# A change to a kernel

A Trainium2 kernel in raw Bass. Each change is traced through the code before it is run; then its result is given, and at the end why.

## The inputs

From the reference program:

~~~python
D_MODEL = 1024
BATCH = 1
SEQ = 512
DEPTH = 1
HEAD_DIM = D_MODEL // 16
N_FOX_HEADS = 4
N_DIL_HEADS = 4
N_CONV_GROUPS = 4
N_POOL_GROUPS = 4
D_FOX = N_FOX_HEADS * HEAD_DIM
D_DIL = N_DIL_HEADS * HEAD_DIM
D_CONV = N_CONV_GROUPS * HEAD_DIM
D_POOL = N_POOL_GROUPS * HEAD_DIM
D_MIX = D_FOX + D_DIL + D_CONV + D_POOL
POOL_GROUP = D_POOL // N_POOL_GROUPS
IN_SIZES = (D_FOX, D_FOX, D_FOX, D_DIL, D_DIL, D_DIL, D_CONV, D_CONV, D_CONV, D_POOL, N_FOX_HEADS)
D_IN = sum(IN_SIZES)
Q_BLOCK = 128
DILATION_PATTERNS = ((128, 1), (512, 4), (2048, 16))
CONV_WIDTH = 3
POOL_WINDOWS = (2, 4, 8, 16)
N_EXPERTS = 16
N_EXPERT_GROUPS = 4
EXPERTS_PER_GROUP = N_EXPERTS // N_EXPERT_GROUPS
TOP_K = 2
D_EXPERT = D_MODEL // 2
ALPHA = (2 * DEPTH) ** 0.25
BETA = (8 * DEPTH) ** -0.25
LN_EPS = 1e-5
kernel_name = 'hybrid_fox_dilated_conv_pool_grouped_moe'
_drawn_inputs = setup_inputs
def setup_inputs(seed: int = 0) -> dict:
    key = jax.random.key(seed)
    ks = jax.random.split(key, 17)
    f32 = jnp.float32
    nrm = lambda k, shape: jax.random.normal(k, shape, f32)
    return {
        'x': nrm(ks[0], (BATCH, SEQ, D_MODEL)),
        'w_in': nrm(ks[1], (DEPTH, D_MODEL, D_IN)) * D_MODEL ** -0.5,
        'b_f': 2.0 + 0.1 * nrm(ks[2], (DEPTH, N_FOX_HEADS)),
        'conv_w': nrm(ks[3], (DEPTH, CONV_WIDTH, D_CONV)) * CONV_WIDTH ** -0.5,
        'pool_w': nrm(ks[4], (DEPTH, N_POOL_GROUPS, POOL_GROUP, POOL_GROUP)) * POOL_GROUP ** -0.5,
        'pool_scale': 1.0 + 0.02 * nrm(ks[5], (DEPTH, D_POOL)),
        'w_o': nrm(ks[6], (DEPTH, D_MIX, D_MODEL)) * (D_MIX ** -0.5 * BETA),
        'ln1_g': 1.0 + 0.02 * nrm(ks[7], (DEPTH, D_MODEL)),
        'ln1_b': 0.02 * nrm(ks[8], (DEPTH, D_MODEL)),
        'w_router': nrm(ks[9], (D_MODEL, N_EXPERTS)) * D_MODEL ** -0.5,
        'router_bias': 0.01 * nrm(ks[10], (N_EXPERTS,)),
        'w_gate': nrm(ks[11], (DEPTH, N_EXPERTS, D_MODEL, D_EXPERT)) * D_MODEL ** -0.5,
        'w_up': nrm(ks[12], (DEPTH, N_EXPERTS, D_MODEL, D_EXPERT)) * D_MODEL ** -0.5,
        'w_down': nrm(ks[13], (DEPTH, N_EXPERTS, D_EXPERT, D_MODEL)) * (D_EXPERT ** -0.5 * BETA),
        'ln2_g': 1.0 + 0.02 * nrm(ks[14], (DEPTH, D_MODEL)),
        'ln2_b': 0.02 * nrm(ks[15], (DEPTH, D_MODEL)),
    }
def setup_inputs(seed=0):
    import zlib
    import numpy as np
    out = dict(_drawn_inputs(seed))
    spreads = {}
    factors = {'b_f': 26.32, 'pool_scale': 4.196, 'ln2_g': 8.275, 'ln2_b': 8.237}
    for name, (base, spread) in spreads.items():
        noise = np.random.default_rng([zlib.crc32(name.encode()), seed]).standard_normal(out[name].shape)
        drawn = base * np.exp(spread * noise) if base else spread * noise
        out[name] = __import__('jax').numpy.asarray(drawn.astype(out[name].dtype))
    for name, factor in factors.items():
        out[name] = (out[name] * factor).astype(out[name].dtype)
    return out
~~~

## The kernel

This version passes the check below. Parts that the changes do not touch are left out, as marked.

~~~python
from contextlib import ExitStack
import numpy as np
import concourse.bass as bass
from concourse import mybir
F32 = mybir.dt.float32
F32R = mybir.dt.float32r
BF16 = mybir.dt.bfloat16
I32 = mybir.dt.int32
U32 = mybir.dt.uint32
ALU = mybir.AluOpType
ACT = mybir.ActivationFunctionType
AX = mybir.AxisListType
P = 128
S = 512
D = 1024
NT = S // P
NC = D // P
HD = D // 16
GW = 4 * HD
NH = 8
E = 16
EG = 4
F = D // 2
NF = F // P
CAP = 96
# ... lines 26 to 32 left out
EPS = 1e-5
NEG = -1e30
OFF = [P * (i * (i + 1) // 2) for i in range(NT)]
PROBS = P * (NT * (NT + 1) // 2)
# ... lines 37 to 42 left out
UNITS = UNITS0 + [u for f in FILL for u in f] + [("pool", 0), ("pool", 1)]
# ... lines 44 to 49 left out
def unit_count(n):
    return sum(unit_engine(m) == unit_engine(n) for m in range(n + 1))
def unit_no(u):
    return NX + UNITS.index(u)
PIECES = [u for u in UNITS if u[0] != "pool"]
NPIECE = 4
MIX_ORDER = [0, 1, 2, 4, 5, 6, 7, 3]
def last_unit_of(k):
    name = PIECES[k][0]
    return unit_no((name, 1)) if name in ("fv", "dv") else unit_no(PIECES[k])
def piece_of(ap, k):
    name, half = PIECES[k]
# ... lines 62 to 67 left out
C_LOW = C_POOL + 34
C_ROW = C_LOW + 16
C_TOK = C_ROW + 2 * E
NCONST = C_TOK + 1 + NT
# ... lines 72 to 82 left out
        for half in range(2):
# ... lines 84 to 93 left out
    return c, selectors, np.broadcast_to(np.arange(EROWS, dtype=np.float32), (P, EROWS)).copy()
def build(nc, x, w_in, b_f, conv_w, pool_w, pool_scale, w_o, ln1_g, ln1_b, w_router, router_bias,
          w_gate, w_up, w_down, ln2_g, ln2_b, consts, selectors, slot_numbers, out):
    x1_rows = nc.dram_tensor("x1_rows", [S, D], F32, kind="Internal").ap()
# ... lines 98 to 106 left out
    x1_rows_v = x1_rows.rearrange("(t p) d -> t p d", p=P)
    with ExitStack() as ctx:
        start = {}
        def sb(name, shape, dt=F32):
            region = ctx.enter_context(nc.sbuf_tensor(name, shape, dt))
            start[name] = nc.sbuf_base - 4 * int(np.prod(shape[1:]))
            return region
        def rounded(name, region, first, n):
            return nc.alloc_sbuf_tensor_at(name, [P, n], F32R, offset=start[region] + 4 * first)
        def sem(name):
            return ctx.enter_context(nc.semaphore(name))
        WREG = NC * F
# ... lines 119 to 121 left out
        heads_region = sb("heads_region", [P, NH * S])
        v_region = sb("v_region", [P, 2 * NT * GW])
        probs_region = sb("probs_region", [P, 4 * PROBS])
# ... lines 125 to 128 left out
        cst = sb("cst", [P, NCONST])
        small = sb("small", [P, 1492])
        gate_w = [wbuf[:, 3 * b * WREG:(3 * b + 1) * WREG].rearrange("p (c n) -> p c n", c=NC) for b in range(2)]
# ... lines 132 to 138 left out
        o_w = wbuf[:, 3 * WREG:5 * WREG].rearrange("p (c n) -> p c n", c=NC)
# ... lines 140 to 159 left out
        mix_H = rounded("mix_H", "heads_region", 0, NC * S)[:, :].rearrange("p (c s) -> p c s", c=NC)
        mix_L = rounded("mix_L", "mix_region", 0, NC * S)[:, :].rearrange("p (c s) -> p c s", c=NC)
        o_L = low_w[:, 3 * WREG:5 * WREG].rearrange("p (c n) -> p c n", c=NC)
        o_H0 = rounded("o_H0", "wbuf", 5 * WREG, WREG)
        o_H1 = [rounded(f"o_H1_{c}", *place, 512) for c, place in enumerate(
            [("local_region", 512 * c) for c in range(4)]
# ... lines 166 to 171 stand in the diff
        y_sb = mix_region[:, 0:D]
        slots = cbc_region[:, 0:CAP]
        onehot = [cbc_region[:, CAP + b * 2 * CAP:CAP + (b + 1) * 2 * CAP].bitcast(BF16)
                  .rearrange("p (t s) -> p t s", t=NT) for b in range(2)]
        act_g = local_region[:, 2 * NC * CAP:2 * NC * CAP + F]
# ... lines 177 to 184 stand in the diff
        first_gate_L = [down_H[k].rearrange("p (c n) -> p c n", c=2) for k in range(4)]
        xL = [rounded(f"xL{b}", *place, NC * CAP)[:, :].rearrange("p (c s) -> p c s", c=NC)
              for b, place in enumerate([("osb_region", 0), ("cst", C_TRI)])]
        hL = rounded("hL", "cst", C_TRI + NC * CAP, NF * CAP)
        gate_L = [low_w[:, 3 * b * WREG:(3 * b + 1) * WREG].rearrange("p (c n) -> p c n", c=NC) for b in range(2)]
        up_L = [low_w[:, (3 * b + 1) * WREG:(3 * b + 2) * WREG].rearrange("p (c n) -> p c n", c=NC)
# ... lines 191 to 229 left out
        devsq = piece(NT)
        lnv = piece(NT)
        r0 = piece(NT)
        nwt = piece(4)
        rstd = piece(NT)
        nmr = piece(NT)
        sg = piece(64)
        sel = piece(64)
        rank = piece(64)
        inpair = piece(64)
        chosen = piece(64)
        first = piece(64)
        tmp64 = piece(64)
        posm = piece(64)
        gscore = piece(16)
        grank = piece(16)
        gates = piece(2 * NT)
        gsum = piece(NT)
        yrow_f = piece(2 * NT)
        yrow = piece(2 * NT).bitcast(U32)
# ... lines 250 to 259 left out
        bank = [ctx.enter_context(nc.psum_tensor(f"bank{b}", [P, 512], F32)) for b in range(8)]
# ... lines 261 to 267 left out
        g_bank, u_bank, xg_bank, y_bank, idx_bank, h_bank = bank[0], bank[1], bank[2:4], bank[4:6], bank[6], bank[7]
# ... lines 269 to 271 left out
        poolw_in, ln1_in, ln2_in, slots_in, wo_in = (sem("poolw_in"), sem("ln1_in"), sem("ln2_in"), sem("slots_in"),
                                                     sem("wo_in"))
        block_in = [sem(f"block_in_{b}") for b in BLOCKS]
        gate_in = [sem(f"gate_in{b}") for b in range(2)]
# ... lines 276 to 279 left out
        unit_full, unit_act, unit_dve = sem("unit_full"), sem("unit_act"), sem("unit_dve")
# ... lines 281 to 288 left out
        wo_full, wo_free = sem("wo_full"), sem("wo_free")
        mean_ready, rsq_ready, x1p_ready = sem("mean_ready"), sem("rsq_ready"), sem("x1p_ready")
        x1_out = [sem(f"x1_out{t}") for t in range(NT)]
        mix_high, mix_low, o_high, o_low = sem("mix_high"), sem("mix_low"), sem("o_high"), sem("o_low")
        x1t_full, x1t_act = sem("x1t_full"), sem("x1t_act")
        logit_full, esig_ready, chosen_ready, count_full = (sem("logit_full"), sem("esig_ready"),
                                                            sem("chosen_ready"), sem("count_full"))
        tok_ready, yrow_ready, most_ready, ax_ready, ax_last = (sem("tok_ready"), sem("yrow_ready"), sem("most_ready"),
                                                                sem("ax_ready"), sem("ax_last"))
        onehot_ready, idx_full, idx_ready = sem("onehot_ready"), sem("idx_full"), sem("idx_ready")
        rows_in = [sem(f"rows_in{b}") for b in range(2)]
        xg_full, xh_ready, xl_ready = sem("xg_full"), sem("xh_ready"), sem("xl_ready")
        gate_high, gate_low, up_high, up_low, up_low_last, down_high, down_low = (
            sem("gate_high"), sem("gate_low"), sem("up_high"), sem("up_low"), sem("up_low_last"), sem("down_high"),
# ... lines 303 to 308 stand in the diff
                                                "u_full", "h", "y_full", "y", "out", "gate_in", "up_in", "down_in",
                                                "dve", "slots")}
# ... lines 311 to 318 left out
        gathers_begun = sem("gathers_begun")
        def unit_emptied(eng, n):
            eng.wait_ge(unit_act if unit_engine(n) == "act" else unit_dve, unit_count(n))
# ... lines 322 to 327 left out
        def more_chunks(eng, body, after=None):
# ... lines 329 to 339 left out
        def _(sp):
# ... lines 341 to 373 left out
            sp.dma_start(o_w, w_o_v).then_inc(wo_in, 16)
            sp.wait_ge(pool_ready, 2)
            sp.dma_start(ln_gb[:, 0, :], ln1_g.broadcast_to([P, D])).then_inc(ln1_in, 16)
            sp.dma_start(ln_gb[:, 1, :], ln1_b.broadcast_to([P, D])).then_inc(ln1_in, 16)
# ... lines 378 to 380 left out
            sp.dma_start(gate_w[0].rearrange("p c n -> p (c n)"), w_gate_v[0]).then_inc(gate_in[0], 16)
            sp.dma_start(up_w[0].rearrange("p c n -> p (c n)"), w_up_v[0]).then_inc(up_in[0], 16)
            sp.dma_start(down_w[0], w_down_v[0]).then_inc(down_in[0], 16)
            sp.wait_ge(wo_full, 1)
            sp.dma_start(slots, slot_numbers[:, 0:CAP]).then_inc(slots_in, 16)
            sp.wait_ge(wo_full, NT)
# ... lines 387 to 395 stand in the diff
                sp.wait_ge(x1_out[t], 16)
# ... lines 397 to 407 stand in the diff
            sp.dma_start(ln_gb[:, 1, :], ln2_b.broadcast_to([P, D])).then_inc(ln2_in, 16)
# ... lines 409 to 415 stand in the diff
                    sp.wait_ge(g_full, e + 2)
                    sp.dma_start(gate_w[1 - b].rearrange("p c n -> p (c n)"),
                                 w_gate_v[bass.ds(e + 3, 1)].rearrange("e p n -> p (e n)"))\
                        .then_inc(gate_in[1 - b], 16)
# ... lines 420 to 426 left out
            def more(e, j, n):
                sp.dma_start(slots, slot_numbers[:, bass.ds(j * CAP, CAP)]).then_inc(m_step["slots"], 16)
                sp.dma_start(gate_w[0].rearrange("p c n -> p (c n)"),
                             w_gate_v[bass.ds(e, 1)].rearrange("e p n -> p (e n)")).then_inc(m_step["gate_in"], 16)
# ... lines 431 to 437 left out
            sp.wait_ge(y_out, 16 * (E + 1))
            more_chunks(sp, more, lambda: sp.wait_ge(m_step["out"], 16 * E * (CHUNKS - 1)))
# ... lines 440 to 451 left out
        def _(pe):
# ... lines 453 to 476 left out
            def project(u):
# ... lines 478 to 481 left out
                if name in ("fv", "dv"):
# ... lines 483 to 486 left out
                    for j in range(2):
                        t = 2 * half + j
                        tile = o[:, j * GW:(j + 1) * GW]
                        for c in range(NC):
                            high = in_H(k + c // 4)[:, c % 4, :]
# ... lines 492 to 575 left out
            def turn_pair(m):
                pe.wait_ge(head_dve, 2 * m + 2)
                if m:
                    pe.wait_ge(pair_act, m)
                else:
                    pe.wait_ge(cum_act, 6)
                for t in range(NT):
                    mm = nc.tensor.transpose(misc_bank[:, t * P:(t + 1) * P], osb[m % 2][:, t, :], ident)
                mm.then_inc(pair_full, 1)
            for h in range(NH):
# ... lines 586 to 593 left out
                if h and h % 2 == 0:
                    turn_pair(h // 2 - 1)
            pe.wait_ge(poolw_in, 64)
            for c in range(2):
                pe.wait_ge(pool_ready, c + 1)
                o = start_unit(unit_no(("pool", c)))
# ... lines 600 to 618 stand in the diff
                        nc.tensor.matmul(bank[t][:, :], part[:, c, t * P:(t + 1) * P], o_H[half][c],
                                         start=(k == 0 and part is mix_H), stop=False)
                pe.wait_ge(o_low, 4 * half + 4)
                for k, c in enumerate(MIX_ORDER):
                    mm = nc.tensor.matmul(bank[t][:, :], mix_H[:, c, t * P:(t + 1) * P],
                                          o_L[:, c, half * 512:(half + 1) * 512], start=False, stop=(k == NC - 1))
                mm.then_inc(wo_full, 1)
            def turn_x1(t):
                for half in range(2):
# ... lines 628 to 632 left out
                    mm.then_inc(x1t_full, 1)
# ... lines 634 to 682 left out
            def times_high(o, b, w, high_ready, e):
                for c in range(NC):
                    if c % 2 == 0:
                        pe.wait_ge(high_ready, e * 4 + c // 2 + 1)
                    nc.tensor.matmul(o[0:CAP, :], xH[b][:, c, :], w[:, c, :], start=(c == 0), stop=False)
                    nc.tensor.matmul(o[0:CAP, :], xL[b][:, c, :], w[:, c, :], start=False, stop=False)
            def times_low(o, b, w, c, stop=False):
                return nc.tensor.matmul(o[0:CAP, :], xH[b][:, c, :], w, start=False, stop=stop)
# ... lines 691 to 707 left out
            pe.wait_ge(rows_in[0], 16)
# ... lines 709 to 712 left out
            for c in range(NC):
                pe.wait_ge(gate_low, c // 2 + 1)
                mm = times_low(g_bank, 0, first_gate_L[c // 2][:, c % 2, :], c, c == NC - 1)
            mm.then_inc(g_full, 1)
            find_rows(2, 0)
            def expert(e, i, b, ahead):
# ... lines 719 to 731 stand in the diff
                if ahead >= 1:
                    pe.wait_ge(xh_ready, e + 2)
                    pe.wait_ge(xl_ready, e + 2)
                    times_high(g_bank, 1 - b, gate_H, gate_high, e + 1)
                pe.wait_ge(h_ready, e + 1)
                turn_h().then_inc(turned_h, 1)
                if ahead >= 1:
                    for c in range(NC):
                        if c % 2 == 0:
                            pe.wait_ge(gate_low, e * 4 + c // 2 + 5)
# ... lines 742 to 776 left out
        def _(dve):
            steps = [0]
            def done(ins):
                steps[0] += 1
                ins.then_inc(dve_step, 1)
                dve.wait_ge(dve_step, steps[0])
# ... lines 783 to 849 left out
            def empty_turned(h):
                for i in range(3):
                    dve.wait_ge(turn_full, NT * h + i + 1)
                    if h >= 2:
                        dve.wait_ge(head_full, h - 1)
                    nc.vector.tensor_copy(probsT[h % 2][:, OFF[i]:OFF[i + 1]],
                                          turn_bank[i % 2][:, 0:(i + 1) * P]).then_inc(turn_dve, 1)
            def convolve(u):
# ... lines 858 to 860 left out
                if name == "ch":
# ... lines 862 to 867 left out
                    dve.wait_ge(unit_dve, unit_count(n))
# ... lines 869 to 889 left out
            def split_mix(c):
                dve.wait_ge(mix_high, MIX_ORDER.index(c) + 1)
                nc.vector.tensor_tensor(mix_L[:, c, :], mixT[:, c, :], mix_H[:, c, :].bitcast(F32),
                                        ALU.subtract).then_inc(mix_low, 1)
            def split_out(half, k):
                cols = slice(half * 512, (half + 1) * 512)
                dve.wait_ge(o_high, 4 * half + k + 1)
                for c in (2 * k, 2 * k + 1):
# ... lines 898 to 922 stand in the diff
                cols = slice(half * 512, (half + 1) * 512)
                dve.wait_ge(wo_full, NT * half + t + 1)
                dve.wait_ge(x_in[t], 32)
                nc.vector.scalar_tensor_tensor(out=x_sb[:, t, cols], in0=x_sb[:, t, cols], scalar=ALPHA,
                                               in1=bank[t][:, :], op0=ALU.mult, op1=ALU.add,
                                               accum_out=rowsum[:, 2 * t + half:2 * t + half + 1])\
                    .then_inc(wo_free, 1)
            def first_norm(t):
                dve.wait_ge(wo_free, NT + t + 1)
                nc.vector.tensor_scalar(nmean[:, t:t + 1], rowsum[:, 2 * t:2 * t + 1], rowsum[:, 2 * t + 1:2 * t + 2],
                                        -1.0 / D, ALU.add, ALU.mult).then_inc(mean_ready, 1)
# ... lines 934 to 941 left out
                for half in range(2):
                    c = slice(4 * half, 4 * half + 4)
                    nc.vector.scalar_tensor_tensor(out=x1p(t, half), in0=contraction_order(tmp)[:, c, :],
                                                   scalar=rstd[:, t:t + 1],
                                                   in1=contraction_order(ln_gb[:, 1, :])[:, c, :],
                                                   op0=ALU.mult, op1=ALU.add).then_inc(x1p_ready, 1)
# ... lines 948 to 968 left out
            def by_group(ap):
                return ap.rearrange("p (g e) -> p g e", e=4)
# ... lines 971 to 981 left out
            best = grank.unsqueeze(2).broadcast_to([P, 16, 4])
# ... lines 983 to 992 left out
            def number_rows(e, b):
                dve.wait_ge(idx_full, e + 1)
                nc.vector.tensor_copy(idx[b][0:CAP, :], idx_bank[0:CAP, 0:1]).then_inc(idx_ready, 1)
            def split_gates(e, b):
                for k in range(4):
                    c = slice(2 * k, 2 * k + 2)
                    dve.wait_ge(gate_high, e * 4 + k + 1)
                    nc.vector.tensor_tensor(gate_L[b][:, c, :], gate_w[b][:, c, :], gate_H[:, c, :].bitcast(F32),
                                            ALU.subtract).then_inc(gate_low, 1)
            def split_ups(e, b):
                for k in range(3):
                    c = slice(2 * k, 2 * k + 2)
                    dve.wait_ge(up_high, e * 4 + k + 1)
                    nc.vector.tensor_tensor(up_L[b][:, c, :], up_w[b][:, c, :], up_H[:, c, :].bitcast(F32),
                                            ALU.subtract).then_inc(up_low, 1)
            def split_rows(e, b):
                dve.wait_ge(xh_ready, e + 1)
                for k in range(2):
                    c = slice(4 * k, 4 * k + 4)
                    ins = nc.vector.tensor_tensor(xL[b][:, c, :], xg_bank[k][:, 0:4 * CAP]
                                                  .rearrange("p (c s) -> p c s", c=4),
                                                  xH[b][:, c, :].bitcast(F32), ALU.subtract)
# ... lines 1015 to 1017 left out
                mark_slots(b, onehot[b]).then_inc(onehot_ready, 1)
            for b in range(2):
# ... lines 1020 to 1030 stand in the diff
            number_rows(2, 0)
            base = steps[0]
            PER = 2
            def silu_up(step, n, g, src):
                nc.vector.tensor_scalar(g, g, 1.0, None, ALU.add).then_inc(step, 1)
                dve.wait_ge(step, n + 1)
                nc.vector.reciprocal(g, g).then_inc(step, 1)
                dve.wait_ge(step, n + 2)
                return nc.vector.tensor_tensor(g, src, g, ALU.mult)
# ... lines 1040 to 1044 left out
            def expert(e, i, b, ahead):
# ... lines 1046 to 1051 left out
                dve.wait_ge(u_full, e + 1)
                dve.wait_ge(silu_ready, e + 1)
                nc.vector.tensor_tensor(gates_silu, u_bank[0:CAP, :], gates_silu, ALU.mult).then_inc(h_ready, 1)
# ... lines 1055 to 1057 left out
                nc.vector.tensor_tensor(hL[:, :], h_bank[:, 0:NF * CAP], hH[:, :].bitcast(F32), ALU.subtract)\
                    .then_inc(hl_ready, 1)
                if ahead >= 1:
                    split_ups(e + 1, 1 - b)
                    silu(e + 1)
            experts(dve, expert)
            steps[0] = base + PER * E
            done(nc.vector.tensor_scalar(tmp64, rank, 0.5, None, ALU.is_lt))
            done(nc.vector.tensor_tensor(by_group(first), by_group(tmp64), best, ALU.mult))
            by_tile = lambda ap: ap.rearrange("p (t e) -> p t e", e=E)
            done(nc.vector.tensor_tensor(tmp64, sg, chosen, ALU.mult))
            done(nc.vector.tensor_reduce(gsum, by_tile(tmp64), AX.X, ALU.add))
            done(nc.vector.reciprocal(gsum, gsum))
            done(nc.vector.tensor_scalar(inpair, posm, CAP - 0.5, None, ALU.is_gt))
            done(nc.vector.tensor_tensor(by_tile(inpair), by_tile(inpair),
                                         cst[:, C_ROW + E:C_ROW + 2 * E].unsqueeze(1).broadcast_to([P, NT, E]),
                                         ALU.mult))
            done(nc.vector.tensor_tensor(inpair, inpair, posm, ALU.add))
            done(nc.vector.tensor_tensor(by_tile(inpair), by_tile(inpair),
                                         cst[:, C_ROW:C_ROW + E].unsqueeze(1).broadcast_to([P, NT, E]), ALU.add))
            for k in range(2):
                if k == 1:
                    done(nc.vector.tensor_tensor(first, chosen, first, ALU.subtract))
                done(nc.vector.tensor_tensor(tmp64, sg, first, ALU.mult))
                done(nc.vector.tensor_reduce(gates[:, NT * k:NT * k + NT], by_tile(tmp64), AX.X, ALU.add))
                done(nc.vector.tensor_tensor(gates[:, NT * k:NT * k + NT], gates[:, NT * k:NT * k + NT], gsum,
                                             ALU.mult))
                done(nc.vector.tensor_tensor(tmp64, inpair, first, ALU.mult))
                done(nc.vector.tensor_reduce(yrow_f[:, NT * k:NT * k + NT], by_tile(tmp64), AX.X, ALU.add))
            nc.vector.tensor_copy(yrow, yrow_f).then_inc(yrow_ready, 1)
            def more(e, j, n):
                dve.wait_ge(m_step["slots"], n * 16)
                mark_slots(e, onehot[0]).then_inc(m_step["onehot"], 1)
                dve.wait_ge(m_step["idx_full"], n)
                nc.vector.tensor_copy(idx[0][0:CAP, :], idx_bank[0:CAP, 0:1]).then_inc(m_step["idx"], 1)
                dve.wait_ge(m_step["xg_full"], n)
# ... lines 1094 to 1099 left out
                dve.wait_ge(m_step["u_full"], n)
                dve.wait_ge(m_step["dve"], n * 3)
                nc.vector.tensor_tensor(more_hT, u_bank[:, 0:NF * CAP], more_g, ALU.mult).then_inc(m_step["h"], 1)
# ... lines 1103 to 1106 left out
            dve.wait_ge(y_out, 16 * (E + 1))
            more_chunks(dve, more)
            def add_rows(t):
# ... lines 1110 to 1116 left out
                nc.vector.tensor_scalar(nmean[:, t:t + 1], rowsum[:, t:t + 1], -1.0 / D, None,
                                        ALU.mult).then_inc(fin_mean, 1)
# ... lines 1119 to 1149 left out
        def _(act):
            nc.scalar.preload_act_table_set("natural_log_exp_and_others")
            steps = [0]
            def done(ins):
                steps[0] += 1
                ins.then_inc(act_step, 1)
                act.wait_ge(act_step, steps[0])
# ... lines 1157 to 1172 left out
            def empty_unit(u):
                name, half = u
                n = unit_no(u)
                src = unit_bank[n % 2][:, :]
                act.wait_ge(unit_full, n + 1)
                if name in ("fq", "dq"):
                    ins = nc.scalar.mul(qkT[:, 4 * "fd".index(name[0]) + half, :], src, HD ** -0.5)
                elif name in ("fk", "dk"):
                    ins = nc.scalar.copy(qkT[:, 4 * "fd".index(name[0]) + 2 + half, :], src)
                elif name == "cc":
                    if half:
                        unit_emptied(act, unit_no(("cb", 0)))
                    ins = nc.scalar.copy(conv_c, src)
                elif name == "pu":
                    act.wait_ge(pads_ready, 1)
                    ins = nc.scalar.copy(pool_u[half][:, 16:528], src)
                else:
                    act.wait_ge(chan_in, 16 * 8)
                    ins = nc.scalar.mul(mixT[:, 6 + half, :], src, pool_s[:, half:half + 1])
                ins.then_inc(unit_act, 1)
# ... lines 1193 to 1217 left out
            def split_mix(c):
                if c in (4, 5):
                    unit_emptied(act, unit_no(("cb", c - 4)))
                act.wait_ge(pair_act, 3)
                nc.scalar.copy(mix_H[:, c, :], mixT[:, c, :]).then_inc(mix_high, 1)
            def split_out(half, k):
                for c in (2 * k, 2 * k + 1):
                    ins = nc.scalar.copy(o_H[half][c], o_w[:, c, half * 512:(half + 1) * 512])
                ins.then_inc(o_high, 1)
            for h in range(NH):
# ... lines 1228 to 1236 left out
                for k in range(2 * NPIECE + 2 * h, min(2 * NPIECE + 2 * h + 2, len(PIECES))):
                    split_high(k)
                for u in FILL[h]:
# ... lines 1240 to 1247 stand in the diff
                nc.scalar.copy(probsT[h % 2][:, OFF[3]:OFF[3] + NT * P], turn_bank[1][:, :]).then_inc(turn_act, 1)
                if h and h % 2 == 0:
# ... lines 1250 to 1263 stand in the diff
                split_out(1, k)
            def rsqrt(t, src, junk, signal):
                done(nc.scalar.activation(junk, src, ACT.Square, bias=nmean[:, t:t + 1],
                                          accum_out=devsq[:, t:t + 1]))
                done(nc.scalar.activation(lnv[:, t:t + 1], devsq[:, t:t + 1], ACT.Ln, bias=eps, scale=1.0 / D))
                nc.scalar.activation(r0[:, t:t + 1], lnv[:, t:t + 1], ACT.Exp, scale=-0.5).then_inc(signal, 1)
            def empty_x1(t):
                for half in range(2):
# ... lines 1272 to 1282 stand in the diff
                                    x1p(NT - 1, half), ALPHA)
# ... lines 1284 to 1294 stand in the diff
                    ins = nc.scalar.copy(xH[b][:, 4 * k:4 * k + 4, :], xg_bank[k][:, 0:4 * CAP]
                                         .rearrange("p (c s) -> p c s", c=4))
                ins.then_inc(xh_ready, 1)
# ... lines 1298 to 1304 stand in the diff
            def expert(e, i, b, ahead):
                if ahead >= 1:
                    split_rows(e + 1, 1 - b)
                    split_quarters(e + 1, gate_in[1 - b], i * 16 + 16 * (b + 1), gate_w[1 - b], gate_H, gate_high)
                act.wait_ge(down_in[b], i * 16 + 16)
                for c in range(NF):
                    nc.scalar.copy(down_H[c], down_w[b][:, c, :]).then_inc(down_high, 1)
                act.wait_ge(turned_h, e + 1)
                nc.scalar.copy(hH[:, :], h_bank[:, 0:NF * CAP]).then_inc(hh_ready, 1)
# ... lines 1314 to 1334 left out
        def _(pool):
            steps = [0]
            def done(ins):
                steps[0] += 1
                ins.then_inc(pool_step, 1)
                pool.wait_ge(pool_step, steps[0])
# ... lines 1341 to 1362 left out
            low, high = slice(0, 64), slice(64, P)
            for c in range(2):
                pool.wait_ge(unit_act, unit_count(unit_no(("pu", c))))
# ... lines 1366 to 1382 left out
            def wait_apart(signal, value):
                pool.wait_ge(signal, value)
                pool.sem_inc(gathers_begun, 1)
# ... lines 1386 to 1388 left out
            for t in range(NT - 1):
                pool.wait_ge(x1p_ready, 2 * t + 2)
                for half in range(2):
# ... lines 1392 to 1401 stand in the diff
            gather(xg[0][0:CAP, :], x1_rows, idx[0][0:CAP, :], rows_in[0])
            def split_last_ups(e, b):
                c = slice(NC - 2, NC)
                pool.wait_ge(up_high, e * 4 + 4)
                nc.gpsimd.tensor_tensor(up_L[b][:, c, :], up_w[b][:, c, :], up_H[:, c, :].bitcast(F32),
                                        ALU.subtract).then_inc(up_low_last, 1)
            split_last_ups(0, 0)
            def expert(e, i, b, ahead):
                for c in range(NF):
                    if c == 2 and ahead >= 3:
                        wait_apart(idx_ready, e + 4)
# ... lines 1413 to 1415 left out
                    nc.gpsimd.tensor_tensor(down_L[b][:, c, :], down_w[b][:, c, :], down_H[c].bitcast(F32),
                                            ALU.subtract).then_inc(down_low, 1)
# ... lines 1418 to 1424 left out
            pool.wait_ge(y_out, 16 * (E + 1))
            peak_rows = more_chunks(pool, more)
            pool.wait_ge(yrow_ready, 1)
# ... lines 1428 to 1455 left out
~~~

## The check

Each version is built for the chip and then run in the instruction-level simulator with its race detector on. The run must end, and the outputs must be finite and agree with the reference within bounds. A version can fail by a data race, a semaphore race, a deadlock, NaN or inf, wrong values, a read of memory that it has not written, or a refusal by the build. The simulator fills memory that was never written with NaN and refuses most reads of bytes that still belong to an earlier tile. The race detector takes semaphore waits and drains, with what follows from them, as order. Queue order serves between TensorE's matmuls and transposes, except in the row-tile case below; on another engine it does not order a compute instruction's write after an earlier compute instruction's read, whatever the distance. It also counts as data races, when nothing orders them, two engines on one PSUM bank and 32-partition quadrant, reads included; two matmuls from different row tiles of one tiling mode into one bank and quadrant; and two Pool instructions in which different Q7 cores both read or both write the same 16 partitions, the cores being counted from each operand's start partition. A wait on an engine's compute instruction covers its earlier compute instructions. Most reads of SBUF or PSUM bytes last written under another tensor's name are refused, padding included.

## Change 1, to the kernel above

~~~diff
--- before.py
+++ after.py
@@ -166,6 +166,8 @@
             + [("cst", C_TRI), ("cst", C_TRI + 512), ("cbc_region", 512), ("probs_region", WREG)])]
         o_H = [[o_H0[:, 512 * c:512 * (c + 1)] for c in range(NC)], [w[:, :] for w in o_H1]]
         def x1p(t, half):
+            if t == NT - 1:
+                return v_region[:, 512 * half:512 * (half + 1)].rearrange("p (c q) -> p c q", c=4)
             return o_w[:, 2 * t + half, 0:512].rearrange("p (c q) -> p c q", c=4)
         x1T = probs_region[:, 0:NC * S].rearrange("p (c s) -> p c s", c=NC)
         xg = [v_region[:, b * D:(b + 1) * D] for b in range(2)]
@@ -177,8 +179,8 @@
         xH = [rounded(f"xH{b}", "local_region", b * NC * CAP, NC * CAP)[:, :].rearrange("p (c s) -> p c s", c=NC)
               for b in range(2)]
         hH = rounded("hH", "cbc_region", 5 * CAP, NF * CAP)
-        gate_H = rounded("gate_H", "probs_region", 0, WREG)[:, :].rearrange("p (c n) -> p c n", c=NC)
-        up_H = rounded("up_H", "heads_region", 0, WREG)[:, :].rearrange("p (c n) -> p c n", c=NC)
+        gate_H = rounded("gate_H", "heads_region", 0, WREG)[:, :].rearrange("p (c n) -> p c n", c=NC)
+        up_H = rounded("up_H", "probs_region", 0, WREG)[:, :].rearrange("p (c n) -> p c n", c=NC)
         down_H012 = rounded("down_H012", "mix_region", D, 3 * D)
         down_H3 = rounded("down_H3", "probs_region", WREG, D)
         down_H = [down_H012[:, c * D:(c + 1) * D] for c in range(3)] + [down_H3[:, :]]
@@ -303,6 +305,7 @@
             sem("down_low"))
         g_full, eg_ready, silu_ready, u_full, h_ready = (sem("g_full"), sem("eg_ready"), sem("silu_ready"),
                                                          sem("u_full"), sem("h_ready"))
+        u_low_used = sem("u_low_used")
         turned_h, hh_ready, hl_ready = sem("turned_h"), sem("hh_ready"), sem("hl_ready")
         y_full, y_ready, y_out = sem("y_full"), sem("y_ready"), sem("y_out")
         m_step = {n: sem(f"more_{n}") for n in ("onehot", "idx_full", "idx", "rows", "xg_full", "xg", "g_full", "eg",
@@ -387,9 +390,10 @@
             sp.dma_start(down_w[1], w_down_v[1]).then_inc(down_in[1], 16)
             def keep_x1(t):
                 sp.wait_ge(x1p_ready, 2 * t + 2)
-                sp.dma_start(x1_rows_v[t].rearrange("p (a n) -> p a n", a=2), o_w[:, 2 * t:2 * t + 2, 0:512])\
-                    .then_inc(x1_out[t], 16)
-            for t in range(NT):
+                src = (v_region[:, 0:D].rearrange("p (a n) -> p a n", a=2) if t == NT - 1
+                       else o_w[:, 2 * t:2 * t + 2, 0:512])
+                sp.dma_start(x1_rows_v[t].rearrange("p (a n) -> p a n", a=2), src).then_inc(x1_out[t], 16)
+            for t in range(NT - 1):
                 keep_x1(t)
             sp.wait_ge(wo_full, 2 * NT)
             for t in range(2):
@@ -397,11 +401,12 @@
             sp.wait_ge(ax_ready, 2)
             sp.wait_ge(x1t_full, 4)
             sp.dma_start(gate_w[1].rearrange("p c n -> p (c n)"), w_gate_v[1]).then_inc(gate_in[1], 16)
-            for t in range(2, NT):
-                sp.wait_ge(x1_out[t], 16)
-            sp.wait_ge(ax_ready, NT - 1)
-            sp.wait_ge(ax_last, 1)
+            keep_x1(NT - 1)
+            sp.wait_ge(x1_out[2], 16)
+            sp.wait_ge(ax_ready, 3)
+            sp.wait_ge(x1t_full, 6)
             sp.dma_start(up_w[1].rearrange("p c n -> p (c n)"), w_up_v[1]).then_inc(up_in[1], 16)
+            sp.wait_ge(gathers_begun, 2)
             sp.wait_ge(gate_low, 4)
             sp.dma_start(gate_w[0].rearrange("p c n -> p (c n)"), w_gate_v[2]).then_inc(gate_in[0], 16)
             sp.dma_start(ln_gb[:, 0, :], ln2_g.broadcast_to([P, D])).then_inc(ln2_in, 16)
@@ -409,7 +414,7 @@
             sp.sem_inc(y_out, 16)
             def expert(e, i, b, ahead):
                 if ahead >= 2:
-                    sp.wait_ge(u_full, e + 1)
+                    sp.wait_ge(u_low_used, e + 1)
                     sp.dma_start(up_w[b].rearrange("p c n -> p (c n)"),
                                  w_up_v[bass.ds(e + 2, 1)].rearrange("e p n -> p (e n)")).then_inc(up_in[b], 16)
                 if ahead >= 3:
@@ -600,19 +605,20 @@
                 nc.tensor.matmul(o[:, :], pool_wd[:, c, :], pool_u[c][:, 16:528], start=True,
                                  stop=True).then_inc(unit_full, 1)
             weigh_values(NH - 1)
-            turn_pair(3)
             def project_out(t, half):
                 if half == 0 and t == 0:
                     unit_emptied(pe, unit_no(("pool", 0)))
                     unit_emptied(pe, unit_no(("pool", 1)))
                     unit_emptied(pe, unit_no(("cb", 1)))
                     pe.wait_ge(peak_ready, NT * NH)
-                    pe.wait_ge(o_high, 4)
                 if half == 1:
                     pe.wait_ge(wo_free, t + 1)
                     pe.wait_ge(o_high, 8)
                 for k, c in enumerate(MIX_ORDER):
                     if half == 0 and t == 0:
+                        if k == 4:
+                            turn_pair(3)
+                        pe.wait_ge(o_high, c // 2 + 1)
                         pe.wait_ge(mix_high, k + 1)
                         pe.wait_ge(mix_low, k + 1)
                     for part in (mix_H, mix_L):
@@ -719,13 +725,20 @@
                 if ahead >= 1:
                     pe.wait_ge(rows_in[1 - b], i * 16 + 16 * (b + 1))
                     turn_rows(xg[1 - b]).then_inc(xg_full, 1)
-                times_high(u_bank, b, up_H, up_high, e)
                 for c in range(NC):
                     if c == NC - 2:
                         pe.wait_ge(up_low_last, e + 1)
                     elif c % 2 == 0:
                         pe.wait_ge(up_low, e * 3 + c // 2 + 1)
-                    mm = times_low(u_bank, b, up_L[b][:, c, :], c, c == NC - 1)
+                    mm = nc.tensor.matmul(u_bank[0:CAP, :], xH[b][:, c, :], up_L[b][:, c, :], start=(c == 0),
+                                          stop=False)
+                mm.then_inc(u_low_used, 1)
+                for c in range(NC):
+                    if c % 2 == 0:
+                        pe.wait_ge(up_high, e * 4 + c // 2 + 1)
+                    nc.tensor.matmul(u_bank[0:CAP, :], xH[b][:, c, :], up_H[:, c, :], start=False, stop=False)
+                    mm = nc.tensor.matmul(u_bank[0:CAP, :], xL[b][:, c, :], up_H[:, c, :], start=False,
+                                          stop=(c == NC - 1))
                 mm.then_inc(u_full, 1)
                 if ahead >= 3:
                     find_rows(e + 3, 1 - b)
@@ -898,25 +911,24 @@
                     ins = nc.vector.tensor_tensor(o_L[:, c, cols], o_w[:, c, cols], o_H[half][c].bitcast(F32),
                                                   ALU.subtract)
                 ins.then_inc(o_low, 1)
-            for c in MIX_ORDER[:5]:
+            empty_turned(NH - 1)
+            for c in MIX_ORDER[:3]:
                 split_mix(c)
-            empty_turned(NH - 1)
-            for k in range(3):
-                split_out(0, k)
             empty_head(NH - 1)
-            for c in MIX_ORDER[5:7]:
+            for c in MIX_ORDER[3:7]:
                 split_mix(c)
             dve.wait_ge(mix_high, NC)
             nc.vector.tensor_tensor(mix_L[:, 3, :], misc_bank[:, :], mix_H[:, 3, :].bitcast(F32),
                                     ALU.subtract).then_inc(mix_low, 1)
-            split_out(0, 3)
+            for k in range(4):
+                split_out(0, k)
             def rsqrt_refined(t):
                 r = r0[:, t:t + 1]
-                done(nc.vector.tensor_scalar(nwt[:, 0:1], devsq[:, t:t + 1], 1.0 / D, EPS, ALU.mult, ALU.add))
-                done(nc.vector.scalar_tensor_tensor(out=nwt[:, 1:2], in0=r, scalar=r, in1=nwt[:, 0:1],
+                done(nc.vector.tensor_scalar(nwt[:, 0:1], devsq[:, t:t + 1], -0.5 / D, -0.5 * EPS, ALU.mult, ALU.add))
+                done(nc.vector.scalar_tensor_tensor(out=nwt[:, 1:2], in0=nwt[:, 0:1], scalar=r, in1=r,
                                                     op0=ALU.mult, op1=ALU.mult))
-                done(nc.vector.tensor_scalar(nwt[:, 2:3], nwt[:, 1:2], -0.5, 1.5, ALU.mult, ALU.add))
-                done(nc.vector.tensor_tensor(rstd[:, t:t + 1], nwt[:, 2:3], r, ALU.mult))
+                done(nc.vector.scalar_tensor_tensor(out=rstd[:, t:t + 1], in0=nwt[:, 1:2], scalar=1.5, in1=r,
+                                                    op0=ALU.add, op1=ALU.mult))
             def contraction_order(ap):
                 return ap.rearrange("p (q c) -> p c q", c=NC)
             def add_x(t, half):
@@ -1020,11 +1032,6 @@
                 number_rows(b, b)
             done(nc.vector.tensor_reduce(most_f[0:1, :], count_bank[0:1, 64:80], AX.X, ALU.max))
             nc.vector.tensor_copy(most[0:1, :], most_f[0:1, :]).then_inc(most_ready, 1)
-            for k in range(4):
-                dve.wait_ge(gate_high, k + 1)
-                c = slice(2 * k, 2 * k + 2)
-                nc.vector.tensor_tensor(first_gate_L[k], gate_w[0][:, c, :], gate_H[:, c, :].bitcast(F32),
-                                        ALU.subtract).then_inc(gate_low, 1)
             split_rows(0, 0)
             mark_slots(2, onehot[0]).then_inc(onehot_ready, 1)
             split_ups(0, 0)
@@ -1240,8 +1247,11 @@
                     if unit_engine(unit_no(u)) == "act":
                         empty_unit(u)
                 if h == NH - 1:
-                    for c in MIX_ORDER[:5]:
-                        split_mix(c)
+                    split_mix(0)
+                    split_mix(1)
+                    act.wait_ge(wo_in, 16)
+                    act.wait_ge(unit_full, last_unit_of(len(PIECES) - 1) + 1)
+                    split_out(0, 0)
                 act.wait_ge(turn_full, NT * (h + 1))
                 if h >= 2:
                     act.wait_ge(head_full, h - 1)
@@ -1250,14 +1260,16 @@
                     m = h // 2 - 1
                     act.wait_ge(pair_full, m + 1)
                     nc.scalar.copy(mixT[:, m, :], misc_bank[:, :]).then_inc(pair_act, 1)
-            act.wait_ge(wo_in, 16)
-            act.wait_ge(unit_full, last_unit_of(len(PIECES) - 1) + 1)
-            for k in range(NT):
-                split_out(0, k)
-            for half in range(2):
-                empty_unit(("pool", half))
-                act.wait_ge(unit_act, unit_count(unit_no(("pool", half))))
-                split_mix(6 + half)
+            empty_unit(("pool", 0))
+            empty_unit(("pool", 1))
+            split_out(0, 1)
+            for k, c in enumerate((2, 4, 5, 6, 7)):
+                if c == 5:
+                    split_out(0, 2)
+                if c == 6:
+                    act.wait_ge(unit_act, unit_count(unit_no(("pool", 1))))
+                    split_out(0, 3)
+                split_mix(c)
             act.wait_ge(pair_full, 4)
             nc.scalar.copy(mix_H[:, 3, :], misc_bank[:, :]).then_inc(mix_high, 1)
             for k in range(NT):
@@ -1272,11 +1284,19 @@
                     act.wait_ge(x1t_full, 2 * t + half + 1)
                     nc.scalar.copy(x1T[:, 4 * half:4 * half + 4, t * P:(t + 1) * P],
                                    turn_bank[half][:, :].rearrange("p (c q) -> p c q", c=4)).then_inc(x1t_act, 1)
+            def split_quarters(e, loaded, count, w, high, high_ready, quarters=range(4)):
+                act.wait_ge(loaded, count)
+                for k in quarters:
+                    c = slice(2 * k, 2 * k + 2)
+                    nc.scalar.copy(high[:, c, :], w[:, c, :]).then_inc(high_ready, 1)
             for t in range(NT):
                 act.wait_ge(mean_ready, t + 1)
                 rsqrt(t, x_sb[:, t, :], squares, rsq_ready)
                 if t:
                     empty_x1(t - 1)
+                if t == NT - 1:
+                    act.wait_ge(wo_full, 2 * NT)
+                    split_quarters(0, gate_in[0], 16, gate_w[0], gate_H, gate_high, range(0, 1))
             empty_x1(NT - 1)
             for half in range(2):
                 ins = nc.scalar.mul(x_sb[:, NT - 1, :].rearrange("p (q c) -> p c q", c=NC)[:, 4 * half:4 * half + 4, :],
@@ -1284,11 +1304,6 @@
             ins.then_inc(ax_last, 1)
             act.wait_ge(logit_full, NT)
             nc.scalar.activation(sg, logit_bank[:, 0:64], ACT.Exp, scale=-1.0).then_inc(esig_ready, 1)
-            def split_quarters(e, loaded, count, w, high, high_ready):
-                act.wait_ge(loaded, count)
-                for k in range(4):
-                    c = slice(2 * k, 2 * k + 2)
-                    nc.scalar.copy(high[:, c, :], w[:, c, :]).then_inc(high_ready, 1)
             def split_rows(e, b):
                 act.wait_ge(xg_full, e + 1)
                 for k in range(2):
@@ -1298,7 +1313,6 @@
             def exp_gates(e):
                 act.wait_ge(g_full, e + 1)
                 nc.scalar.activation(act_g[0:CAP, :], g_bank[0:CAP, :], ACT.Exp, scale=-1.0).then_inc(eg_ready, 1)
-            split_quarters(0, gate_in[0], 16, gate_w[0], gate_H, gate_high)
             split_rows(0, 0)
             split_quarters(0, up_in[0], 16, up_w[0], up_H, up_high)
             exp_gates(0)
@@ -1392,10 +1406,16 @@
                     ins = nc.gpsimd.tensor_scalar(x_sb[:, t, :].rearrange("p (q c) -> p c q", c=NC)
                                                   [:, 4 * half:4 * half + 4, :], x1p(t, half), ALPHA, None, ALU.mult)
                 ins.then_inc(ax_ready, 1)
+            pool.wait_ge(wo_full, 2 * NT)
+            for k in range(4):
+                pool.wait_ge(gate_high, k + 1)
+                c = slice(2 * k, 2 * k + 2)
+                nc.gpsimd.tensor_tensor(first_gate_L[k], gate_w[0][:, c, :], gate_H[:, c, :].bitcast(F32),
+                                        ALU.subtract).then_inc(gate_low, 1)
             for t in range(NT):
                 pool.wait_ge(x1_out[t], 16)
             for b in range(2):
-                pool.wait_ge(idx_ready, b + 1)
+                wait_apart(idx_ready, b + 1)
                 gather(xg[b][0:CAP, :], x1_rows, idx[b][0:CAP, :], rows_in[b])
             pool.wait_ge(idx_ready, 3)
             pool.wait_ge(xg_full, 1)
~~~

### Trace

1. Inventory, in diff order.
- `x1p`: tile 3 moves from `o_w` to `v_region[0:1024]`.
- `gate_H` and `up_H` swap `probs_region` and `heads_region`.
- New semaphore `u_low_used`.
- SP: `keep_x1(3)` is issued later with its own source; the guards before the `up_w[1]` load change; `gathers_begun` 2 is waited; the `up_w[b]` refill waits `u_low_used`.
- PE: `turn_pair(3)` moves inside `project_out`, with `o_high` waits per chunk; the u bank takes its low products first.
- DVE: the order of `split_mix`, `empty_head` and `split_out` changes; `rsqrt_refined` is reworked; the `first_gate_L` loop is removed.
- ACT: new order of `split_mix`, `split_out` and the pool units; `split_quarters` gains `quarters`, is called at t = 3 with `range(0, 1)`, and the full gate call is removed.
- Pool: the `first_gate_L` loop is added before the gathers, and `wait_apart` is used on the first two gathers.

2. Is `v_region` free for `x1p(3)`? Its earlier readers on PE are the value matmuls of `weigh_values`, issued before `project_out`. DVE adds x only after `wo_full`, a PE increment that covers earlier PE work. The later overwriter is `gather(xg[0]...)`. Pool waits `x1_out[3]`, which covers the DMA's read. The ACT multiply that reads `x1p(3)` precedes `esig_ready`, and the router chain that leads to `idx_ready` uses that exponential. PE's transposes precede `logit_full`. That placement is ordered.

3. Does the `up_w[1]` load overwrite live `o_w`? WREG is 4096 floats and each chunk of `o_w` takes 1024, so `up_w[1]` covers chunks 4 to 7. Of these, tile 2 holds chunks 4 and 5. SP waits `x1_out[2]`, `ax_ready` 3 and `x1t_full` 6: the DMA, Pool's read and PE's six half transposes. Tile 3 is no longer there, so `ax_last` is not needed. The projection itself is covered by `wo_full` 2·NT.

4. Does the new order of `mix_high` and `o_high` close a cycle? ACT gives mix 0, 1, then o 1; at the end o 2, mix 2, mix 4, o 3, mix 5, o 4, mix 6, mix 7, then mix 3 after `pair_full` 4. PE at k = 0, 1 needs o 1; k = 2 needs o 2; k = 3 (c = 4) needs o 3. At k = 4 it runs `turn_pair(3)`, which needs `head_dve` 8. DVE does its first three mixes and then `empty_head(7)`, which needs PE's `weigh_values(7)`, issued earlier. The waits `o_low` come after all eight k, and DVE's `split_out` comes last. `mix_high` 3 for DVE needs ACT past the two pool units, which PE issued before `weigh_values(NH - 1)`. No cycle shows in the printed lines. The FILL lists are left out, so how early the last piece unit fills is not visible.

5. Is the refinement the same number? nwt0 = -0.5(var + eps), nwt1 = nwt0·r·r, and the result is (nwt1 + 1.5)·r. That is the former Newton step, and each of the four ops goes through `done`.

6. u bank: the first matmul is the low product at c = 0 with `start=(c == 0)`; all others use start False, with stop on the last. The first clears the bits once, so the sum is the same 24 products. `u_low_used` rises once per expert, and SP waits e + 1. The refill of `up_w[b]` also overwrites what ACT, DVE and Pool read; low products need `up_low` and `up_low_last`, which follow `up_high`, so those reads are covered.

7. `gate_H` in `heads_region`: the bytes were `mix_H`, last read by the projection; ACT waits `wo_full` 2·NT before writing. `up_H` lies over `x1T`; ACT writes it after `logit_full` NT, which covers PE's reads. `first_gate_L` lies over `mix_L` and an `o_H1` chunk; Pool waits `wo_full` 2·NT. Pool's operands are all SBUF, so they are legal.

8. How many times is `gate_high` raised before its consumers need it? In the passing code ACT ran `split_quarters(0, gate_in[0], 16, gate_w[0], gate_H, gate_high)` with four quarters, and every expert index counts `e * 4`. The new default is `quarters=range(4)`, but the only call for expert 0 is in the t loop:
`split_quarters(0, gate_in[0], 16, gate_w[0], gate_H, gate_high, range(0, 1))`.
At t = 0, 1, 2 it is not reached. At t = 3 it runs k = 0 alone, so `gate_high` = 1. The full call before `split_rows(0, 0)` is deleted.

9. Might the other three quarters be elsewhere? ACT after the loop reads `empty_x1(NT - 1)`, the two multiplies with `ax_last`, `logit_full`, the exponential, the definitions, `split_rows(0, 0)`, the up quarters and `exp_gates(0)`. These lines are contiguous across the hunks and the printed text. No left-out line lies between them. A left-out incrementer in unchanged code would already have broken the `e * 4` count, since the old call supplied all four.

10. Following the consequence. Pool's added loop at k = 0 waits `gate_high` 1 and passes, so `gate_low` = 1. At k = 1 it waits `gate_high` 2. The next source of that semaphore is ACT's `expert(0, ...)`, with `split_quarters(e + 1, ...)`. Before it ACT must pass `split_rows(0, 0)`, that is `act.wait_ge(xg_full, e + 1)` = 1. `xg_full` comes from PE transposing `xg[0]`, which needs `pe.wait_ge(rows_in[0], 16)`. `rows_in[0]` comes from Pool's first gather, issued after its loop. So Pool waits on ACT, ACT on PE, and PE on Pool. The cycle is closed on every schedule.

11. Remaining places. SP waits `gathers_begun` 2 and `gate_low` 4 and stops there too. DVE waits `xh_ready` in `split_rows(0, 0)`. The extra two increments of `gathers_begun` may meet waits in left-out lines; their values are not visible, and they lie beyond the stop. No earlier unordered access was found in steps 2 to 7.

12. Weighing: the stop at `gate_high` 2 is certain and independent of timing. A race in the reordered projection phase is only possible, through unseen lines, and none was shown. The forecast is that the run stalls with Pool at `pool.wait_ge(gate_high, k + 1)` for k = 1, a deadlock.

Verdict before the run: it deadlocks (chance of passing: 3 in 100).

### Result

The version deadlocked.

~~~text
DeadlockException: Deadlock detected!
simulate(): machine quiescent with 41 timeline(s) still parked — deadlock:
  core 0 I-153: parked on SemWait { wait: SyncWait { sync_type: semaphore, id: 252, ant_name: Some("gathers_begun"), wait_mode: sem_ge_imm, wait_value: Some(2), wait_reg: None }, receive_overhead_ns: 0 }
  core 0 I-1802: parked on SemWait { wait: SyncWait { sync_type: semaphore, id: 186, ant_name: Some("rows_in0"), wait_mode: sem_ge_imm, wait_value: Some(16), wait_reg: None }, receive_overhead_ns: 29 }
  core 0 I-3278: parked on SemWait { wait: SyncWait { sync_type: semaphore, id: 189, ant_name: Some("xh_ready"), wait_mode: sem_ge_imm, wait_value: Some(1), wait_reg: None }, receive_overhead_ns: 7 }
[cut]
~~~

## Trying a fix

Steps 8 to 10 found it: `gate_high` stops at 1, so Pool never reaches its gathers. Hence `gathers_begun` 2 (I-153), `rows_in0` 16 (I-1802) and `xh_ready` 1 (I-3278) stay unmet; the list is cut. Quarters 1 to 3 must be supplied before ACT's `split_rows(0, 0)`.

~~~diff
--- before.py
+++ after.py
@@ -1314,4 +1314,5 @@
                 act.wait_ge(g_full, e + 1)
                 nc.scalar.activation(act_g[0:CAP, :], g_bank[0:CAP, :], ACT.Exp, scale=-1.0).then_inc(eg_ready, 1)
+            split_quarters(0, gate_in[0], 16, gate_w[0], gate_H, gate_high, range(1, 4))
             split_rows(0, 0)
             split_quarters(0, up_in[0], 16, up_w[0], up_H, up_high)
~~~

`gate_high` reaches 4 before ACT waits for `xg_full`, so Pool finishes `gate_low` and gathers. The early quarter stays in the loop, and the others follow `logit_full` NT, which orders them after the x1 work. The refill of `gate_w[0]` waits `gate_low` 4, so `gate_in[0]` keeps its count. The remaining risk is a fault the stall hid: the expert phase with the swapped regions, or a left-out use of `gathers_begun`, now two higher. Chance of passing: 85 in 100.

The patched version passed the check.

The run confirms that three more raises of `gate_high` before `split_rows(0, 0)` let the program end with right values; the patched version was not run on a chip. It is a cure and fills the rest of `gate_H`. The one wait it adds, for `gate_in[0]` 16, was already met at the early quarter. The reordered projection and the `gathers_begun` counts passed together.

## Why change 1 failed

The rule comes from the code: a wait needs as many increments as it names, and they must not stand behind a wait that is met only by what the consumer does afterwards. Before the change, one call with four quarters stood before `split_rows(0, 0)`, and DVE, not Pool, formed the low parts from them, after `number_rows(b, b)`, so the first two gathers did not depend on them. A chip would hang too; the Trainium skill's "Debugging Trainium Hangs" lists unsatisfiable semaphore waits as a usual cause.

The trace in hindsight. The forecast was right. Steps 8 to 10 decided it, and they hold. Step 5 miscounts: the reworked `rsqrt_refined` has three ops, each in `done`; the former one had four. Its algebra holds, and the slip has no bearing on the stall.

Step 4 rests partly on left-out lines, among them the body of `empty_head` and the FILL lists. Step 11 leaves the later `gathers_begun` values open, and the failing run could not settle them, since Pool never reached `wait_apart`. The patched version keeps the projection order, the `v_region` placement and both `wait_apart` calls, and it passed, so the check found no fault in what steps 2 to 7 and 11 left open. The trace named no second fault.

To carry over. When one call that raises a semaphore several times is split or moved, sum the increments that all remaining calls make before each wait that counts them. Check too that none of them stands, on its own engine, behind a wait that is met only after the consumer has passed.
